# A change to a kernel

A Trainium2 kernel in raw Bass. Each change is traced through the code before it is run; then its result is given, and at the end why.

## The inputs

From the reference program:

~~~python
D_MODEL = 1024
BATCH = 1
SEQ = 1024
DEPTH = 2
CTX_LEN = 256
GRID_W = 64
F32 = jnp.float32
GLA_HEADS = 4
GLA_DK = 64
GLA_DV = 64
GLA_GATE_RANK = 16
GLA_GATE_NORM = 16.0
GLA_CHUNK = 64
DIFF_HEADS = 4
DIFF_DH = 32
DIFF_DV = 2 * DIFF_DH
SWA_HEADS = 8
SWA_KV_HEADS = 2
SWA_Q_PER_KV = SWA_HEADS // SWA_KV_HEADS
SWA_DH = 64
WINDOW = 128
BLOCK = 128
ROPE_BASE = 10000.0
GLA_QK_W = GLA_HEADS * GLA_DK
GLA_V_W = GLA_HEADS * GLA_DV
DIFF_QK_W = DIFF_HEADS * 2 * DIFF_DH
DIFF_V_W = DIFF_HEADS * DIFF_DV
SWA_Q_W = SWA_HEADS * SWA_DH
SWA_KV_W = SWA_KV_HEADS * SWA_DH
IN_SPLITS = (GLA_QK_W, GLA_QK_W, GLA_V_W, GLA_V_W, GLA_GATE_RANK, GLA_GATE_RANK,
             DIFF_QK_W, DIFF_QK_W, DIFF_V_W, SWA_Q_W, SWA_KV_W, SWA_KV_W)
IN_WIDTH = 2 * GLA_QK_W + 2 * GLA_V_W + 2 * GLA_GATE_RANK + 2 * DIFF_QK_W + DIFF_V_W + SWA_Q_W + 2 * SWA_KV_W
MIX_WIDTH = GLA_V_W + DIFF_V_W + SWA_Q_W
FFN_HIDDEN = ((8 * D_MODEL // 3 + 255) // 256) * 256
def setup_inputs(seed: int = 0) -> dict:
    key = jax.random.key(seed)
    ks = jax.random.split(key, 20)
    D = D_MODEL
    def nrm(k, shape, s):
        return jax.random.normal(k, shape, F32) * s
    return {
        'x': nrm(ks[0], (BATCH, SEQ, D), 1.0),
        'c': nrm(ks[1], (BATCH, D), 1.0),
        'ctx': nrm(ks[2], (BATCH, CTX_LEN, D), 1.0),
        'c_ctx': nrm(ks[3], (D,), 1.0),
        'w_ada': nrm(ks[4], (DEPTH, D, 6 * D), 0.5 * D ** -0.5),
        'b_ada': nrm(ks[5], (DEPTH, 6 * D), 0.02),
        'w_in': nrm(ks[6], (DEPTH, D, IN_WIDTH), D ** -0.5),
        'w_gla_gate': nrm(ks[7], (DEPTH, 2, GLA_GATE_RANK, GLA_QK_W), GLA_GATE_RANK ** -0.5),
        'b_gla_gate': nrm(ks[8], (DEPTH, 2, GLA_QK_W), 0.1),
        'gla_norm_g': 1.0 + nrm(ks[9], (DEPTH, GLA_DV), 0.02),
        'diff_lambda': nrm(ks[10], (DEPTH, 4, DIFF_DH), 0.1),
        'diff_norm_g': 1.0 + nrm(ks[11], (DEPTH, DIFF_DV), 0.02),
        'swa_sink': nrm(ks[12], (DEPTH, SWA_HEADS), 0.5),
        'w_out': nrm(ks[13], (DEPTH, MIX_WIDTH, D), MIX_WIDTH ** -0.5 * DN_BETA),
        'ln_g': 1.0 + nrm(ks[14], (DEPTH, 2, D), 0.02),
        'ln_b': nrm(ks[15], (DEPTH, 2, D), 0.02),
        'w_ffn_gate': nrm(ks[16], (DEPTH, D, FFN_HIDDEN), D ** -0.5),
        'w_ffn_up': nrm(ks[17], (DEPTH, D, FFN_HIDDEN), D ** -0.5),
        'w_ffn_down': nrm(ks[18], (DEPTH, FFN_HIDDEN, D), FFN_HIDDEN ** -0.5 * DN_BETA),
    }
def setup_inputs(seed=0):
    import zlib
    import numpy as np
    out = dict(_drawn_inputs(seed))
    spreads = {}
    factors = {'ctx': 5.035,
     'b_ada': 4.993,
     'w_gla_gate': 7.588,
     'b_gla_gate': 8.0,
     'gla_norm_g': 51.24,
     'diff_lambda': 8.0,
     'diff_norm_g': 44.266,
     'swa_sink': 200.0}
    for name, (base, spread) in spreads.items():
        noise = np.random.default_rng([zlib.crc32(name.encode()), seed]).standard_normal(out[name].shape)
        drawn = base * np.exp(spread * noise) if base else spread * noise
        out[name] = __import__('jax').numpy.asarray(drawn.astype(out[name].dtype))
    for name, factor in factors.items():
        out[name] = (out[name] * factor).astype(out[name].dtype)
    return out
~~~

## The kernel

This version passes the check below. Parts that the changes do not touch are left out, as marked.

~~~python
import math
from contextlib import ExitStack
import concourse.bass as bass
import concourse.mybir as mybir
F32 = mybir.dt.float32
F32R = mybir.dt.float32r
I32 = mybir.dt.int32
ALU = mybir.AluOpType
ACT = mybir.ActivationFunctionType
AX = mybir.AxisListType
P = 128
LAYERS = 2
D = 1024
KT = D // P
N_CTX, N_LAT = 256, 1024
T = N_CTX + N_LAT
CTX_TILES, LAT_TILES = N_CTX // P, N_LAT // P
TILES = CTX_TILES + LAT_TILES
BANK = 512
CHUNKS = [(256, 512), (768, 512), (0, 256)]
LAT_CHUNKS = CHUNKS[:2]
# ... lines 22 to 26 left out
T_Z, T_GQ, T_GK, T_GV, T_GO, T_DV, T_SV = 0, 1, 3, 5, 7, 9, 11
T_DQ, T_DK, T_SQ, T_SK = 12, 14, 16, 20
IN_TILES = 21
PLAIN_TILES = 12
HEAD_DQ, HEAD_DK, HEAD_SQ, HEAD_SK = 0, 2 * P, 4 * P, 8 * P
HEAD_ROWS = 9 * P
PAD_T = T + P
GATE_RANK = 16
GATE_NORM = 16.0
CH = 128
NCH = T // CH
# ... lines 38 to 40 left out
SWA_KEYS = N_CTX + 3 * P
EPS = 1e-6
ALPHA = (2.0 * LAYERS) ** 0.25
def peeled(eng, first, end, body):
    body(first, True)
    if end - first > 1:
        with eng.Fori(first + 1, end) as i:
            body(i, False)
def wait_apart(eng, sem, value, passed):
    eng.wait_ge(sem, value)
    eng.sem_inc(passed, 1)
def wait_count(eng, sem, value):
    if not isinstance(value, int) or value > 0:
        eng.wait_ge(sem, value)
class Live:
    def __init__(self, r, units, before):
        self.r, self.units, self.before = r, units, before
# ... lines 58 to 60 left out
def staggered(eng, first, end, units, lag, step, inline=1):
    inline = min(inline, end - first)
# ... lines 63 to 65 left out
    if end > first + inline:
        with eng.Fori(first + inline, end) as i:
            for r in range(units):
                step(i, r, Live(r, units, None))
    for r in range(units, units + lag):
        step(end - 1, r, Live(r, units, (end - 1 - first) * units))
# ... lines 72 to 83 left out
def modulation(nc, t, res):
    with nc.cleanup_on_exit(), ExitStack() as ctx:
# ... lines 86 to 89 left out
        B = sb("ada_b", [2, 4, BANK])
        R = sb("ada_rows", [2, 4, BANK])
        acc = ps("ada_acc", [P, 4, BANK])
# ... lines 93 to 99 left out
        def _(sp):
            sp.dma_start(cT[:, :, :], t["cT"]).then_inc(c_in, 16)
            for n, (l, c) in enumerate(chunks):
# ... lines 103 to 109 left out
        def _(act):
            act.wait_ge(c_in, 16)
            act.activation(cs[:, :, :], cT[:, :, :], ACT.Silu).then_inc(c_silu, 1)
            for n, (l, c) in enumerate(chunks):
# ... lines 114 to 118 left out
        def _(pe):
            pe.wait_ge(c_silu, 1)
            for n in range(len(chunks)):
# ... lines 122 to 124 left out
                for k in range(KT):
                    mm = pe.matmul(acc[0:2, n % 4, :], cs[:, k, :], W[:, n % 4, k, :], start=(k == 0), stop=(k == KT - 1))
                mm.then_inc(product_done, 1)
        @block.vector
        def _(dve):
            for n in range(len(chunks)):
# ... lines 131 to 133 left out
                dve.tensor_tensor(R[:, n % 4, :], acc[0:2, n % 4, :], B[:, n % 4, :], ALU.add).then_inc(row_done, 1)
def norm_tiles(nc, t, res, kind, layer, tiles, last):
    with nc.cleanup_on_exit(), ExitStack() as ctx:
# ... lines 137 to 177 left out
        if chunked:
# ... lines 179 to 181 left out
            acc = ps(nm + "ada_acc", [P, 2, BANK])
# ... lines 183 to 211 left out
        def chunk(i, u):
            if kind == "input" and isinstance(i, int) and i + u // 2 == 0:
                return 1, bass.ds((i * 2 + u) * BANK, BANK)
            return (layer if kind == "input" else layer + 1), bass.ds(i * 2 * BANK + (u + 2) * BANK, BANK)
        def stream(i, u):
            return 0 if isinstance(i, int) and 2 * i + u < CTX_TILES else 1
        def src_rows(i, s):
            if kind == "input" or (attn and layer == 0):
                return t["ctx"][s * P:(s + 1) * P, :] if stream(i, s) == 0 else t["x"][bass.ds(i * 2 * P + (s * P - N_CTX), P), :]
            return t["h_mid" if not attn else "h_next"][bass.ds(i * 2 * P + s * P, P), :]
        def dst_rows(i, u):
            if last:
                return t["out"][bass.ds(i * 2 * P + (u * P - N_CTX), P), :]
            return t["h_mid" if attn else "h_next"][bass.ds(i * 2 * P + u * P, P), :]
        def stagger(eng, step):
            back = SPLIT if modulated else NEXT
            staggered(eng, first_pair, end_pair, 2, back, step, inline=(back + 1) // 2 + (1 if len(streams) == 2 else 0))
        @block.sync
        def _(sp):
# ... lines 231 to 235 left out
            def step(i, r, live):
# ... lines 237 to 249 left out
                if live(0):
                    s = r % 2
                    if attn:
                        wait_count(sp, mix_lo, count(i, r) - 1)
                        sp.dma_start(mix[:, 0, :, :], t["mix"].rearrange("(k p) n -> p k n", p=P)[:, :, bass.ds(i * 2 * P + s * P, P)]).then_inc(mix_in, 16)
# ... lines 255 to 274 left out
        def _(pe):
            if attn:
                pe.wait_ge(wo_lo, KT)
            def step(i, r, live):
# ... lines 279 to 288 left out
                if has_chunk(i, r - MUL, live, MUL):
# ... lines 290 to 293 left out
                    for k in range(KT):
                        mm = pe.matmul(acc[0:2, s, :], res["silu_c"][:, k, :], aW[:, s, k, :], start=(k == 0), stop=(k == KT - 1))
# ... lines 296 to 307 left out
        def _(dve):
            if attn:
                for k in range(KT):
                    dve.wait_ge(wo_hi, k + 1)
                    dve.tensor_tensor(wolo[:, k, :], staging[k % NS], wohi[:, k, :].bitcast(F32), ALU.subtract).then_inc(wo_lo, 1)
# ... lines 313 to 327 left out
            def step(i, r, live):
                if post and live(SUM):
# ... lines 330 to 336 left out
                    else:
                        y = res["y"][:, bass.ds(i * 2 + u, 1), :].rearrange("p a b -> p (a b)")
# ... lines 339 to 357 left out
                if modulated and live(SPLIT):
                    u, s = r - SPLIT, (r - SPLIT) % 2
                    dve.wait_ge(u_done, count(i, u))
                    dve.tensor_copy(uhi[:, :, bass.ds(i * 2 * P + u * P, P)], x[:, s, :].rearrange("p (k n) -> p k n", k=KT)).then_inc(u_hi, 1)
                if modulated and live(NEXT):
                    normalizers(i, r - NEXT, 1)
                if has_chunk(i, r - BIAS, live, BIAS):
# ... lines 365 to 369 left out
                    dve.tensor_tensor(aR[:, s, :], acc[0:2, s, :], aB[:, s, :], ALU.add).then_inc(row_done, 1)
            stagger(dve, step)
        @block.scalar
        def _(act):
            act.wait_ge(eps_set, 1)
            if attn:
                for k in range(KT):
                    act.wait_ge(wo_in[k % NS], 16 * (k // NS + 1))
                    act.copy(wohi[:, k, :], staging[k % NS]).then_inc(wo_hi, 1)
# ... lines 379 to 389 left out
            def step(i, r, live):
                if attn and live(0):
# ... lines 392 to 394 left out
                    act.copy(mhi[:, s, :, :], mix[:, 0, :, :]).then_inc(mix_hi, 1)
# ... lines 396 to 403 left out
                    normalize(i, r - SUM, 0, h)
                if modulated and live(NEXT):
                    normalize(i, r - NEXT, 1, x)
            stagger(act, step)
        @block.gpsimd
        def _(pool):
            pool.memset(eps[:, :], EPS).then_inc(eps_set, 1)
            for st in streams:
                if modulated:
                    for dst, at in ((shift, next_mod[1]), (scale, next_mod[2])):
                        pool.dma_start(dst[:, st, :], t["mod"][next_mod[0], 1 - st, at * D:(at + 1) * D].rearrange("(k p) -> p k", p=P)).then_inc(const_in, 16)
                if post:
                    pool.dma_start(gate[:, st, :], t["mod"][layer, 1 - st:2 - st, gate_at * D:(gate_at + 1) * D].to_broadcast([P, D])).then_inc(const_in, 16)
            if post:
                pool.dma_start(lng[:, :], t["ln_g"][layer, ln_at:ln_at + 1, :].to_broadcast([P, D])).then_inc(const_in, 16)
                pool.dma_start(lnb[:, :], t["ln_b"][layer, ln_at:ln_at + 1, :].to_broadcast([P, D])).then_inc(const_in, 16)
            pool.wait_ge(const_in, const_loads)
            def step(i, r, live):
                if attn and live(0):
                    s = r % 2
                    pool.wait_ge(mix_hi, count(i, r))
                    pool.tensor_tensor(mlo[:, s, :, :], mix[:, 0, :, :], mhi[:, s, :, :].bitcast(F32), ALU.subtract).then_inc(mix_lo, 1)
                if post and live(SUM):
                    u, s = r - SUM, (r - SUM) % 2
                    pool.wait_ge(normed[0], count(i, u))
                    pool.tensor_tensor(h[:, s, :], h[:, s, :], lng[:, :], ALU.mult).then_inc(h_scaled, 1)
                if modulated and live(SPLIT):
                    u, s = r - SPLIT, (r - SPLIT) % 2
                    at = bass.ds(i * 2 * P + u * P, P)
                    pool.wait_ge(u_hi, count(i, u))
                    pool.tensor_tensor(ulo[:, :, at], x[:, s, :].rearrange("p (k n) -> p k n", k=KT), uhi[:, :, at].bitcast(F32), ALU.subtract).then_inc(u_lo, 1)
            stagger(pool, step)
def input_projection(nc, t, res, layer):
    with nc.cleanup_on_exit(), ExitStack() as ctx:
        sb, ps, sem = allocators(nc, ctx, f"in{layer}_")
        nm = f"in{layer}_"
        uhi, ulo = res["uhi"], res["ulo"]
        raw = sb(nm + "raw", [P, 2, D])
        whi = sb(nm + "whi", [P, 2, KT, P], F32R)
        wlo = sb(nm + "wlo", [P, 2, KT, P], F32R)
        stage = sb(nm + "stage", [P, 2, T])
        swap = sb(nm + "swap", [P, 2, N_LAT])
        cos = sb(nm + "cos", [P, 2, N_LAT])
        sin = sb(nm + "sin", [P, 2, N_LAT])
        zero = sb(nm + "zero", [P, P])
        shi = sb(nm + "shi", [P, 2, T], F32R)
        slo = sb(nm + "slo", [P, 2, T], F32R)
        acc = ps(nm + "acc", [P, 2, 3, BANK])
        raw_in = [sem(f"raw_in{s}") for s in range(2)]
        passed = sem("passed")
        rope_in, zero_set, pad_out = sem("rope_in"), sem("zero_set"), sem("pad_out")
        w_hi, w_ready, chunk_done, evacuated = sem("w_hi"), sem("w_ready"), sem("chunk_done"), sem("evacuated")
        swapped, cos_done, sin_done, roped = sem("swapped"), sem("cos_done"), sem("sin_done"), sem("roped")
        out_hi, out_lo = sem("out_hi"), sem("out_lo")
        stored = [sem(f"stored{s}") for s in range(2)]
        stored_hl = [sem(f"stored_hl{s}") for s in range(2)]
# ... lines 460 to 472 stand in the diff
            if tail:
                body(IN_TILES - 1, pairs, 0, False)
        @block.sync
        def _(sp):
            sp.dma_start(cos[:, :, :], t["rope_cos"].rearrange("a p n -> p a n")).then_inc(rope_in, 16)
            sp.dma_start(sin[:, :, :], t["rope_sin"].rearrange("a p n -> p a n")).then_inc(rope_in, 16)
            def body(n, i, s, first):
                if not first:
                    sp.wait_ge(w_ready, n - 1)
                sp.dma_start(raw[:, s, :], t["w_in"][layer][bass.ds(n * P, P), :]).then_inc(raw_in[s], 16)
            each_tile(sp, body)
        @block.gpsimd
        def _(pool):
            pool.memset(zero[:, :], 0.0).then_inc(zero_set, 1)
            pool.wait_ge(zero_set, 1)
            pool.dma_start(t["proj"][T_SV * P:(T_SV + 1) * P, T:PAD_T], zero[:, :]).then_inc(pad_out, 16)
            for part in range(2):
                pool.dma_start(t["heads"][part, HEAD_SK:HEAD_SK + P, T:PAD_T], zero[:, :]).then_inc(pad_out, 16)
            pool.wait_ge(rope_in, 32)
            def split(n, i, s, first):
                pool.wait_ge(w_hi, n + 1)
                pool.tensor_tensor(wlo[:, s, :, :], raw[:, s, :].rearrange("p (k n) -> p k n", k=KT),
                                   whi[:, s, :, :].bitcast(F32), ALU.subtract).then_inc(w_ready, 1)
            each_tile(pool, split)
            pool.wait_ge(pad_out, 48)
        @block.tensor
# ... lines 499 to 511 stand in the diff
            def split(n, i, s, first):
                act.wait_ge(raw_in[s], i * 16 + 16)
                if not first:
# ... lines 515 to 523 stand in the diff
                evacuate(n, s)
                act.wait_ge(evacuated, (n + 1) * NCHK)
                act.dma_start(t["proj"][bass.ds(n * P, P), 0:T], stage[:, s, :]).then_inc(stored[s], 16)
            def finish_rope(n, i, s, first):
                if first:
                    act.wait_ge(stored[s], PLAIN_TILES // 2 * 16)
                else:
                    act.wait_ge(out_lo, n - PLAIN_TILES - 1)
                evacuate(n, s)
                act.wait_ge(out_lo, n - PLAIN_TILES + 1)
                at = bass.ds((n - PLAIN_TILES) * P, P)
                act.dma_start(t["heads"][0, at, 0:T], shi[:, s, :].bitcast(F32)).then_inc(stored_hl[s], 16)
                act.dma_start(t["heads"][1, at, 0:T], slo[:, s, :].bitcast(F32)).then_inc(stored_hl[s], 16)
            split(0, 0, 0, True)
            split(1, 0, 1, True)
            for finish, lo, hi in ((finish_plain, 0, PLAIN_TILES // 2), (finish_rope, PLAIN_TILES // 2, pairs - 1)):
                def two(i, first):
# ... lines 541 to 547 stand in the diff
            finish_rope(2 * pairs, pairs, 0, False)
            for s in range(2):
                act.wait_ge(stored[s], 16 * PLAIN_TILES // 2)
                act.wait_ge(stored_hl[s], 32 * ((IN_TILES - PLAIN_TILES + 1 - s) // 2))
        @block.vector
        def _(dve):
            dve.wait_ge(rope_in, 32)
            def rope(n, i, s, table, first=False):
                m = n - PLAIN_TILES + 1
                x = stage[:, s, N_CTX:T]
                wait_apart(dve, evacuated, (n + 1) * NCHK, passed)
                dve.stream_shuffle(swap[:, s, :], x, MASK).then_inc(swapped, 1)
                dve.wait_ge(swapped, m)
                dve.tensor_tensor(x, x, cos[:, table, :], ALU.mult).then_inc(cos_done, 1)
                dve.tensor_tensor(swap[:, s, :], swap[:, s, :], sin[:, table, :], ALU.mult).then_inc(sin_done, 1)
                dve.wait_ge(cos_done, m)
                dve.wait_ge(sin_done, m)
                dve.tensor_tensor(x, x, swap[:, s, :], ALU.add).then_inc(roped, 1)
                dve.wait_ge(roped, m)
                if not first:
                    dve.wait_ge(stored_hl[s], (i - PLAIN_TILES // 2) * 32)
                dve.tensor_copy(shi[:, s, :], stage[:, s, :]).then_inc(out_hi, 1)
                dve.wait_ge(out_hi, m)
                dve.tensor_tensor(slo[:, s, :], stage[:, s, :], shi[:, s, :].bitcast(F32), ALU.subtract).then_inc(out_lo, 1)
            for s in range(2):
                rope(PLAIN_TILES + s, PLAIN_TILES // 2, s, 0, True)
            for lo, hi, table in ((T_DQ // 2 + 1, T_SQ // 2, 0), (T_SQ // 2, pairs, 1)):
                with dve.Fori(lo, hi) as i:
                    for s in range(2):
                        rope(i * 2 + s, i, s, table)
            rope(IN_TILES - 1, pairs, 0, 1)
def gated_linear_attention(nc, t, res, layer):
    with nc.cleanup_on_exit(), ExitStack() as ctx:
        sb, ps, sem = allocators(nc, ctx, f"gla{layer}_")
        nm = f"gla{layer}_"
        ident = res["ident"]
        FLAT = [(0, 512), (512, 512), (1024, 256)]
        DI = [(d, i) for d in range(2) for i in range(2)]
        q = sb(nm + "q", [P, 2, T])
        k = sb(nm + "k", [P, 2, T])
        vT = sb(nm + "vT", [P, 2, T])
        V = sb(nm + "V", [P, TILES, 2 * P])
        z = sb(nm + "z", [2 * GATE_RANK, T])
        wg = sb(nm + "wg", [2 * GATE_RANK, 2, 2 * P])
        bg = sb(nm + "bg", [P, 2, 2])
        normg = sb(nm + "normg", [P, 1])
        reset = sb(nm + "reset", [P, T])
        B = sb(nm + "B", [P, 4, T])
        Dc = sb(nm + "D", [P, 2, T])
        X = sb(nm + "X", [P, 2, T])
        Qe = sb(nm + "Qe", [P, 4, T])
        KeT = sb(nm + "KeT", [P, 2, NCH, P])
        dec = sb(nm + "dec", [P, 4, NCH])
        S = sb(nm + "S", [P, 4, NCH, P])
        A = sb(nm + "A", [P, 2, 2, NCH, CH])
        masks = sb(nm + "masks", [P, 2 * len(LEVELS) + 1, CH], I32)
        block_mean = sb(nm + "block_mean", [P, P])
        eps = sb(nm + "eps", [P, 1])
        UNIT = ps(nm + "unit", [P, 2, 3 * BANK])
        TR = ps(nm + "tr", [P, 2, BANK])
        load = {n: sem(f"gla_{n}_in") for n in ("q", "k", "v", "z", "w", "b", "mask", "bm", "g", "go")}
        zeroed, wg_zero = sem("zeroed"), sem("wg_zero")
        reset_one, reset_set, q_scaled = sem("reset_one"), sem("reset_set"), sem("q_scaled")
        v_turned, v_copied = sem("v_turned"), sem("v_copied")
        logits, abs_done, exp_of_abs, log_done, min_done, gate_done, scanned = (
            sem("logits"), sem("abs_done"), sem("exp_of_abs"), sem("log_done"), sem("min_done"), sem("gate_done"), sem("scanned"))
        d_done, e_done, x_done, unit_done, copied = sem("d_done"), sem("e_done"), sem("x_done"), sem("unit_done"), sem("copied")
        qe_e, qe_done, ke_turned, ke_copied, dec_done = sem("qe_e"), sem("qe_done"), sem("ke_turned"), sem("ke_copied"), sem("dec_done")
        u_done, state = sem("u_done"), sem("state")
        o_done, o_copied, squared, mean_done, rms_done = sem("o_done"), sem("o_copied"), sem("squared"), sem("mean_done"), sem("rms_done")
        inv_done, silu_done, gate_ready, normed, gated, stored = (
            sem("inv_done"), sem("silu_done"), sem("gate_ready"), sem("normed"), sem("gated"), sem("stored"))
        block = ctx.enter_context(nc.Block())
        NL = len(LEVELS)
        UNITS0 = 4
        NPAIR = 4 * NL
        BORDER = [1, 0] + list(range(NCH - 1, 1, -1))
        ORDER = [list(range(NCH)), BORDER]
        def halves(ap, m):
            return ap.rearrange("p (n h m) -> p n h m", h=2, m=m)
        def min_steps(g):
            per = [4, 4, 1]
            return (g // 3) * (NCH - 1) + sum(per[:g % 3 + 1])
        proj = t["proj"]
        @block.sync
        def _(sp):
            sp.dma_start(z[:, :], proj[T_Z * P:T_Z * P + 2 * GATE_RANK, 0:T]).then_inc(load["z"], 16)
            sp.wait_ge(wg_zero, 1)
            for d in range(2):
                sp.dma_start(wg[d * GATE_RANK:(d + 1) * GATE_RANK, d, :], t["w_gate"][layer, d]).then_inc(load["w"], 16)
                sp.dma_start(bg[:, d, :], t["b_gate"][layer, d:d + 1, :].rearrange("a (i p) -> p (a i)", p=P)).then_inc(load["b"], 16)
            sp.dma_start(k[:, :, :], proj[T_GK * P:(T_GK + 2) * P, 0:T].rearrange("(i p) n -> p i n", p=P)).then_inc(load["k"], 16)
            sp.dma_start(q[:, :, :], proj[T_GQ * P:(T_GQ + 2) * P, 0:T].rearrange("(i p) n -> p i n", p=P)).then_inc(load["q"], 16)
            sp.dma_start(masks[:, :, :], t["gla_masks"]).then_inc(load["mask"], 16)
            sp.dma_start(vT[:, :, :], proj[T_GV * P:(T_GV + 2) * P, 0:T].rearrange("(i p) n -> p i n", p=P)).then_inc(load["v"], 16)
# ... lines 643 to 646 left out
            sp.dma_start(vT[:, :, :], proj[T_GO * P:(T_GO + 2) * P, 0:T].rearrange("(i p) n -> p i n", p=P)).then_inc(load["go"], 16)
            for i in range(2):
                sp.wait_ge(gated, i + 1)
                sp.dma_start(t["mix"][i * P:(i + 1) * P, :], X[:, i, :]).then_inc(stored, 16)
            sp.wait_ge(stored, 32)
        @block.gpsimd
        def _(pool):
# ... lines 654 to 672 left out
            for j, (d, i) in enumerate(DI):
# ... lines 674 to 679 left out
        def _(pe):
            pe.wait_ge(load["z"], 16)
            pe.wait_ge(load["w"], 32)
            for n, (d, i) in enumerate(DI):
# ... lines 684 to 686 left out
                for t0, tn in FLAT:
                    mm = pe.matmul(UNIT[:, n % 2, t0:t0 + tn], wg[:, d, i * P:(i + 1) * P], z[:, t0:t0 + tn], start=True, stop=True)
# ... lines 689 to 724 left out
            for j, (d, i) in enumerate(DI):
# ... lines 726 to 733 left out
                for c0 in range(0, len(order), 4):
                    if g >= 2:
                        pe.wait_ge(state, 2 * min_steps(g - 2))
                    for a, c in enumerate(order[c0:c0 + 4]):
# ... lines 738 to 753 left out
            for i in range(2):
                pe.wait_ge(squared, i + 1)
                pe.wait_ge(o_copied, i + 1)
                for t0, tn in FLAT:
                    mm = pe.matmul(UNIT[:, i, t0:t0 + tn], block_mean[:, :], Dc[:, i, t0:t0 + tn], start=True, stop=True)
                mm.then_inc(mean_done, 1)
        @block.scalar
        def _(act):
            act.wait_ge(load["b"], 32)
            for n, (d, i) in enumerate(DI):
# ... lines 764 to 773 left out
            for i in range(2):
                for c0 in range(0, TILES, 4):
                    n = min(4, TILES - c0)
                    act.wait_ge(v_turned, g + 1)
                    act.copy(V[:, c0:c0 + n, i * P:(i + 1) * P], TR[:, g % 2, 0:n * P].rearrange("p (c f) -> p c f", f=P)).then_inc(v_copied, 1)
# ... lines 779 to 782 left out
            for j, (d, i) in enumerate(DI):
                end = B[:, j, :].rearrange("p (c n) -> p c n", n=CH)[:, :, CH - 1 if d == 0 else 0]
                act.activation(dec[:, j, :], end, ACT.Exp, scale=1.0 / GATE_NORM).then_inc(dec_done, 1)
            act.wait_ge(unit_done, UNITS0)
            for j in range(4):
# ... lines 788 to 791 left out
                act.copy(KeT[:, j % 2, :, :], UNIT[:, j % 2, 0:T].rearrange("p (c f) -> p c f", f=P)).then_inc(ke_copied, 1)
# ... lines 793 to 795 left out
            for i in range(2):
                act.wait_ge(o_done, i + 1)
                act.copy(X[:, i, :], UNIT[:, i, 0:T]).then_inc(o_copied, 1)
# ... lines 799 to 803 left out
        def _(dve):
# ... lines 805 to 809 left out
            for n, (d, i) in enumerate(DI):
# ... lines 811 to 816 left out
                dve.tensor_tensor(X[:, n % 2, :], B[:, n, :], Dc[:, n % 2, :], ALU.subtract).then_inc(gate_done, 1)
# ... lines 818 to 827 left out
            def distances(n):
# ... lines 829 to 835 left out
                lo, hi = (0, 1) if d == 0 else (1, 0)
                dve.tensor_tensor(x[:, :, lo, :], mid, b[:, :, lo, :], ALU.subtract).then_inc(d_done, 1)
                dve.tensor_tensor(x[:, :, hi, :], b[:, :, hi, :], mid, ALU.subtract).then_inc(d_done, 1)
# ... lines 839 to 855 left out
            for j, (d, i) in enumerate(DI):
                dve.wait_ge(x_done, 2 * (NPAIR - 1) + 2 + max(0, j - 1))
                b = B[:, j, :].rearrange("p (c n) -> p c n", n=CH)
                end = (b[:, :, CH - 1:CH] if d == 0 else b[:, :, 0:1]).to_broadcast([P, NCH, CH])
                dve.tensor_tensor(Dc[:, j % 2, :].rearrange("p (c n) -> p c n", n=CH), end, b, ALU.subtract).then_inc(d_done, 1)
            dve.wait_ge(dec_done, 4)
            g, n = 0, 0
            for j, (d, i) in enumerate(DI):
# ... lines 864 to 876 left out
            for j, (d, i) in enumerate(DI):
# ... lines 878 to 890 left out
def sliding_window_attention(nc, t, res, layer, tiles):
    with nc.cleanup_on_exit(), ExitStack() as ctx:
# ... lines 893 to 899 left out
        groups = [(b, tile, g) for b, tile in enumerate(tiles) for g in range(2)]
# ... lines 901 to 933 left out
        stored = [sem(f"stored{s}") for s in range(2)]
        block = ctx.enter_context(nc.Block())
        VG = [(0, 4), (4, 4), (8, 3)]
        LOCAL = N_CTX + 256
        heads = t["heads"]
# ... lines 939 to 945 left out
        def _(sp):
            for half in range(2):
                rows = slice(64 * half, 64 * half + 64)
                sp.dma_start(khh[rows, :, :].bitcast(F32), heads[0, HEAD_SK:HEAD_SK + P, :].rearrange("(g p) n -> p g n", p=64)).then_inc(k_in, 16)
                sp.dma_start(kll[rows, :, :].bitcast(F32), heads[1, HEAD_SK:HEAD_SK + P, :].rearrange("(g p) n -> p g n", p=64)).then_inc(k_in, 16)
            for b, tile in enumerate(tiles):
                if b >= 2:
                    sp.wait_ge(scores, (b - 1) * H)
                for part in range(2):
                    sp.dma_start(qhl[64 * part:64 * part + 64, b % 2, :, :].bitcast(F32),
                                 heads[part, HEAD_SQ:HEAD_SQ + 4 * P, tile * P:(tile + 1) * P].rearrange("(a p) n -> p a n", p=64)).then_inc(tile_in[b % 2], 16)
        @block.gpsimd
        def _(pool):
            pool.dma_start(vT[:, :], t["proj"][T_SV * P:(T_SV + 1) * P, :]).then_inc(v_in, 16)
# ... lines 960 to 967 left out
        def _(pe):
            pe.wait_ge(v_in, 16)
            for g, (a, n) in enumerate(VG):
# ... lines 971 to 976 left out
            def score(n, j):
# ... lines 978 to 985 left out
                mm = pe.matmul(SC[:, u % 2, 256:512], st, khh[:, g, 0:N_CTX], start=True, stop=False)
                if keys_of(n) > N_CTX:
                    pe.matmul(SC[:, u % 2, 512:896], st, khh[:, g, local], start=True, stop=False)
                mm = pe.matmul(SC[:, u % 2, 256:512], st, kll[:, g, 0:N_CTX], start=False, stop=True)
                if keys_of(n) > N_CTX:
# ... lines 991 to 1027 left out
        def _(act):
            for g, (a, n) in enumerate(VG):
                act.wait_ge(v_turned, g + 1)
                act.copy(Vhl[:, a:a + n, :, 0, :], TR[:, g % 2, 0:n * P].rearrange("p (c g f) -> p c g f", g=2, f=SWA_DH)).then_inc(v_hi, 1)
# ... lines 1032 to 1040 left out
            def high(m, c):
# ... lines 1042 to 1045 left out
                act.copy(phi[:, x % PTS, :], TR[:, x % 2, :]).then_inc(hi_done, 1)
            def output_low(m):
# ... lines 1048 to 1050 left out
                act.copy(olo[:, m % 2, :], O[64:128, m % 2, :]).then_inc(olo_done, 1)
            def store(m):
# ... lines 1053 to 1055 left out
                act.dma_start(t["mix"][rows, tile * P:(tile + 1) * P].rearrange("(j p) n -> p j n", p=64),
                              oT[:, m % 2, :].rearrange("p (j n) -> p j n", j=J)).then_inc(stored[m % 2], 16)
# ... lines 1058 to 1072 left out
            for s in range(2):
                act.wait_ge(stored[s], 16 * ((NG + 1 - s) // 2))
        @block.vector
        def _(dve):
            dve.wait_ge(sink_in, 16)
            dve.tensor_scalar(nsink[:, :], sink[:, :], -1.0, None, ALU.mult).then_inc(nsink_done, 1)
            for g, (a, n) in enumerate(VG):
                dve.wait_ge(v_hi, g + 1)
                dve.tensor_tensor(Vhl[:, a:a + n, :, 1, :], TR[:, g % 2, 0:n * P].rearrange("p (c g f) -> p c g f", g=2, f=SWA_DH),
                                  Vhl[:, a:a + n, :, 0, :].bitcast(F32), ALU.subtract).then_inc(v_lo, 1)
# ... lines 1083 to 1105 left out
            def low(m, c):
                x = first_turn[m] + c
                dve.wait_ge(hi_done, x + 1)
                dve.tensor_tensor(plo[:, x % PTS, :], TR[:, x % 2, :], phi[:, x % PTS, :].bitcast(F32), ALU.subtract).then_inc(lo_done, 1)
            def output(m):
                dve.wait_ge(olo_done, m + 1)
                if m >= 2:
                    dve.wait_ge(stored[m % 2], 16 * (m // 2))
# ... lines 1114 to 1130 left out
def differential_attention(nc, t, res, layer, tiles):
    with nc.cleanup_on_exit(), ExitStack() as ctx:
# ... lines 1133 to 1143 left out
        t0, tn = tiles[0] * P, len(tiles) * P
# ... lines 1145 to 1177 left out
        sq_done, mean_done, rms_done, inv_done, normed, stored = (
            sem("sq_done"), sem("mean_done"), sem("rms_done"), sem("inv_done"), sem("normed"), sem("stored"))
# ... lines 1180 to 1190 left out
        def stagger(eng, step):
            if first_pair < first_latent:
                staggered(eng, first_pair, first_latent, UN, LAG, step)
            staggered(eng, first_latent, end_pair, UN, LAG, step)
        @block.sync
        def _(sp):
            heads = t["heads"]
            for j, part in enumerate((0, 1, 0)):
                sp.dma_start(ks[32 * j:32 * j + 32, :, :].bitcast(F32), heads[part, HEAD_DK:HEAD_DK + 2 * P, 0:T].rearrange("(a p) n -> p a n", p=32)).then_inc(k_in, 16)
            def body(i, first):
                for s in range(2):
                    if not first:
                        sp.wait_ge(scores, 2 * (done(i, s * H + H - 1) - UN))
                    for j, part in enumerate((0, 0, 1)):
                        sp.dma_start(qs[32 * j:32 * j + 32, s, :, :].bitcast(F32),
                                     heads[part, HEAD_DQ:HEAD_DQ + 2 * P, bass.ds(i * 2 * P + s * P, P)].rearrange("(a p) n -> p a n", p=32)).then_inc(q_in[s], 16)
            peeled(sp, first_pair, end_pair, body)
            for i in range(2):
                sp.wait_ge(normed, i + 1)
                sp.dma_start(t["mix"][(2 + i) * P:(3 + i) * P, t0:t0 + tn], oT[:, i, t0:t0 + tn]).then_inc(stored, 16)
            sp.wait_ge(stored, 32)
        @block.tensor
        def _(pe):
            pe.wait_ge(const_in, 80)
            for g, (i, a, n) in enumerate(VG):
# ... lines 1216 to 1227 left out
            def step(i, r, live):
                if live(0):
# ... lines 1230 to 1232 left out
                    for c in range(2):
                        wait_count(pe, exp_done, 2 * (done(i, r) - 1) + c - 1)
                        for a, n in KEYCH[:1 if is_ctx(i) else 3]:
                            n = min(n, N_CTX) if is_ctx(i) else n
# ... lines 1237 to 1262 left out
            for i in range(2):
                pe.wait_ge(sq_done, i + 1)
                for a, n in KEYCH:
                    n = min(n, tn - a)
# ... lines 1267 to 1270 left out
        def _(act):
            for g, (i, a, n) in enumerate(VG):
                act.wait_ge(v_turned, g + 1)
                act.copy(V[:, a:a + n, i * P:(i + 1) * P], TR[:, g % 2, 0:n * P].rearrange("p (c f) -> p c f", f=P)).then_inc(v_copied, 1)
# ... lines 1275 to 1277 left out
            def step(i, r, live):
# ... lines 1279 to 1285 left out
                def take(u, g):
# ... lines 1287 to 1290 left out
                    act.copy(WT[:, u % 2, a * P:(a + n) * P], TR[:, g % 2, 0:n * P]).then_inc(copied[g], 1)
# ... lines 1292 to 1303 left out
            for i in range(2):
                act.activation(E[:, 0, i, 0:tn], oT[:, i, t0:t0 + tn], ACT.Square).then_inc(sq_done, 1)
            for i in range(2):
                act.wait_ge(mean_done, i + 1)
                act.activation(E[:, 1, i, 0:tn], SC[:, i, 0:tn], ACT.Sqrt, bias=eps[:, 0:1]).then_inc(rms_done, 1)
        @block.gpsimd
        def _(pool):
            pool.dma_start(vT[:, :, :], t["proj"][T_DV * P:(T_DV + 2) * P, 0:T].rearrange("(i p) n -> p i n", p=P)).then_inc(const_in, 16)
# ... lines 1312 to 1329 left out
        def _(dve):
# ... lines 1331 to 1337 left out
            dve.tensor_tensor(ldiff[:, :], lexp[:, 1:2], lexp[:, 0:1], ALU.subtract).then_inc(lam, 1)
# ... lines 1339 to 1341 left out
            def step(i, r, live):
# ... lines 1343 to 1361 left out
                if live(3):
# ... lines 1363 to 1365 left out
                    dve.tensor_copy(oT[rows, h // 2, bass.ds(i * 2 * P + u // H * P, P)], TR[rows, 1, 0:P]).then_inc(o_done, 1)
            stagger(dve, step)
            for i in range(2):
                o = oT[:, i, t0:t0 + tn]
                dve.wait_ge(rms_done, i + 1)
                dve.reciprocal(E[:, 1, i, 0:tn], E[:, 1, i, 0:tn]).then_inc(inv_done, 1)
                dve.wait_ge(inv_done, i + 1)
                dve.scalar_tensor_tensor(o, o, g1[:, 0:1], E[:, 1, i, 0:tn], ALU.mult, ALU.mult).then_inc(normed, 1)
def swiglu(nc, t, res, layer, chunks):
    with nc.cleanup_on_exit(), ExitStack() as ctx:
# ... lines 1376 to 1379 left out
        order = [tt for t0, tn in chunks for tt in range(t0 // P, (t0 + tn) // P)]
        chunk_of = {tt: c for c, (t0, tn) in enumerate(chunks) for tt in range(t0 // P, (t0 + tn) // P)}
# ... lines 1382 to 1391 left out
        ACC = ps(nm + "acc", [P, 2, BANK])
# ... lines 1393 to 1399 left out
        def grouped(eng, body):
            body(0, True, False)
            with eng.Fori(1, G - 1) as g:
                body(g, False, False)
            body(G - 1, False, True)
        @block.sync
        def _(sp):
            def body(g, first, last):
                for j in range(6):
                    if not (first and j < 3):
                        sp.wait_ge(w_ready, g * 6 + j - 2)
                    sp.dma_start(raw[:, j % 3, :], t["w_ffn"][layer][bass.ds(g * 6 * P + j * P, P), :]).then_inc(raw_in[j % 3], 16)
            grouped(sp, body)
        def release(eng, g, j):
            if j == 0:
                eng.wait_ge(up_done, g * 2 * NC)
            elif j in (1, 2):
                eng.wait_ge(y_done, g * NY)
            elif j == 3:
                eng.wait_ge(gate_done, g * 2 * NC + NC)
            elif j == 4:
                eng.wait_ge(up_done, g * 2 * NC + NC)
            else:
                eng.wait_ge(gate_done, g * 2 * NC + 2 * NC)
        @block.scalar
        def _(act):
            def split(g, j, reused=True):
# ... lines 1427 to 1429 left out
                act.copy(whi[:, j % 3, :], raw[:, j % 3, :]).then_inc(w_hi, 1)
            def silu(g, f, first):
                for c, (t0, tn) in enumerate(chunks):
# ... lines 1433 to 1436 left out
                    act.activation(sg[:, c, 0:tn], GT[:, c, 0:tn], ACT.Silu).then_inc(silu_done, 1)
            def body(g, first, last):
                silu(g, 0, first)
                split(g, 3)
                split(g, 4)
                silu(g, 1, first)
                split(g, 5)
                if not last:
                    for j in range(3):
                        split(g + 1, j)
            for j in range(3):
                split(0, j, False)
            grouped(act, body)
        @block.gpsimd
        def _(pool):
            pool.memset(Y[:, :, :], 0.0).then_inc(y_zero, 1)
            def split(g, j):
                pool.wait_ge(w_hi, g * 6 + j + 1)
                pool.tensor_tensor(wlo[:, j % 3, :], raw[:, j % 3, :], whi[:, j % 3, :].bitcast(F32), ALU.subtract).then_inc(w_ready, 1)
            def hidden(g, f):
                for c, (t0, tn) in enumerate(chunks):
                    n = g * 2 * NC + f * NC + c + 1
                    wait_apart(pool, mul_done, n, passed)
                    pool.tensor_copy(hhi[:, f, t0:t0 + tn], hf[:, c, 0:tn]).then_inc(hid_hi, 1)
                    pool.wait_ge(hid_hi, n)
                    pool.tensor_tensor(hlo[:, f, t0:t0 + tn], hf[:, c, 0:tn], hhi[:, f, t0:t0 + tn].bitcast(F32), ALU.subtract).then_inc(hid_ready, 1)
            def body(g, first, last):
                split(g, 3)
                hidden(g, 0)
                split(g, 4)
                split(g, 5)
                hidden(g, 1)
                if not last:
                    for j in range(3):
                        split(g + 1, j)
            for j in range(3):
                split(0, j)
            grouped(pool, body)
        @block.tensor
        def _(pe):
            def body(g, first, last):
                for f in range(2):
                    for which, (bank, done, freed) in enumerate(((GT, gate_done, silu_done), (UP, up_done, mul_done))):
                        j = 2 * f + which
                        w = [x[:, j % 3, :].rearrange("p (k n) -> p k n", k=KT) for x in (whi, wlo)]
                        pe.wait_ge(w_ready, g * 6 + j + 1)
                        for c, (t0, tn) in enumerate(chunks):
                            if not (first and f == 0):
                                pe.wait_ge(freed, g * 2 * NC + f * NC + c + 1 - NC)
                            for k in range(KT):
                                mm = product(pe, bank[:, c, 0:tn], w[0][:, k, :], w[1][:, k, :],
                                             uhi[:, k, t0:t0 + tn], ulo[:, k, t0:t0 + tn], k == 0, k == KT - 1)
                            mm.then_inc(done, 1)
                pe.wait_ge(w_ready, g * 6 + 6)
                for n, tt in enumerate(order):
                    pe.wait_ge(hid_ready, g * 2 * NC + NC + chunk_of[tt] + 1)
                    for half in range(2):
                        if not (first and n == 0):
                            pe.wait_ge(y_added, g * NY + 2 * n + half - 1)
                        cols, rows = slice(half * BANK, (half + 1) * BANK), slice(tt * P, (tt + 1) * P)
                        for f in range(2):
                            s = (4 + f) % 3
                            mm = product(pe, ACC[:, half, :], hhi[:, f, rows], hlo[:, f, rows],
                                         whi[:, s, cols], wlo[:, s, cols], f == 0, f == 1)
                        mm.then_inc(y_done, 1)
            grouped(pe, body)
        @block.vector
        def _(dve):
            dve.wait_ge(y_zero, 1)
            def body(g, first, last):
                for f in range(2):
                    for c, (t0, tn) in enumerate(chunks):
                        n = g * 2 * NC + f * NC + c + 1
                        dve.wait_ge(silu_done, n)
                        dve.wait_ge(up_done, n)
                        if not (first and f == 0):
                            dve.wait_ge(hid_ready, n - NC)
                        dve.tensor_tensor(hf[:, c, 0:tn], UP[:, c, 0:tn], sg[:, c, 0:tn], ALU.mult).then_inc(mul_done, 1)
                for n, tt in enumerate(order):
                    for half in range(2):
                        cols = slice(half * BANK, (half + 1) * BANK)
                        dve.wait_ge(y_done, g * NY + 2 * n + half + 1)
                        dve.tensor_tensor(Y[:, tt, cols], ACC[:, half, :], Y[:, tt, cols], ALU.add).then_inc(y_added, 1)
            grouped(dve, body)
def build(nc, t):
    with ExitStack() as outer:
# ... lines 1523 to 1537 left out
        for layer in range(LAYERS):
            last = layer == LAYERS - 1
# ... lines 1540 to 1548 left out
            with ExitStack() as ctx:
                operand(ctx, f"second{layer}")
                norm_tiles(nc, t, res, "attention", layer, tiles, False)
                with ExitStack() as inner:
                    res["y"] = inner.enter_context(nc.sbuf_tensor(f"y{layer}", [P, TILES, D], F32))
                    swiglu(nc, t, res, layer, LAT_CHUNKS if last else CHUNKS)
# ... lines 1555 to 1557 left out
def constants():
# ... lines 1559 to 1569 left out
    for which, dim in enumerate((DIFF_DH, SWA_DH)):
# ... lines 1571 to 1588 left out
    left, right = bias[:, :, N_CTX:N_CTX + P], bias[:, :, N_CTX + 2 * P:]
# ... lines 1590 to 1595 left out
def kernel(x, c, ctx, c_ctx, w_ada, b_ada, w_in, w_gla_gate, b_gla_gate, gla_norm_g, diff_lambda,
# ... lines 1597 to 1603 left out
    at = np.cumsum([0, 256, 256, 256, 256, 16, 16, 256, 256, 256, 512, 128, 128])
    gq, gk, gv, go, z, _, dq, dk, dv, sq, sk, sv = [np.arange(a, b) for a, b in zip(at[:-1], at[1:])]
    z = np.arange(at[4], at[4] + P)
# ... lines 1607 to 1610 left out
    groups = [tiled(np.asarray(w)).reshape(LAYERS, FFN_GROUPS, 2, P, D) for w in (w_ffn_gate, w_ffn_up)]
    down = np.asarray(w_ffn_down).reshape(LAYERS, FFN_GROUPS, 2, P, D)
    stream = np.stack([groups[0][:, :, 0], groups[1][:, :, 0], groups[0][:, :, 1], groups[1][:, :, 1],
                       down[:, :, 0], down[:, :, 1]], axis=2)
    arrays = {
# ... lines 1616 to 1622 left out
        "w_ffn": stream.reshape(LAYERS, FFN_GROUPS * 6 * P, D),
# ... lines 1624 to 1628 left out
    for name, shape in (("mod", (LAYERS, 2, ADA)), ("proj", (IN_TILES * P, PAD_T)), ("mix", (D, T)), ("h_mid", (T, D)), ("h_next", (T, D))):
        t[name] = nc.dram_tensor(name + "_scratch", shape, F32, kind="Internal").ap()
    t["heads"] = nc.dram_tensor("heads_scratch", (2, HEAD_ROWS, PAD_T), F32, kind="Internal").ap()
# ... lines 1632 to 1635 left out
~~~

## The check

Each version is built for the chip and then run in the instruction-level simulator with its race detector on. The run must end, and the outputs must be finite and agree with the reference within bounds. A version can fail by a data race, a semaphore race, a deadlock, NaN or inf, wrong values, a read of memory that it has not written, or a refusal by the build. The simulator fills memory that was never written with NaN and refuses most reads of bytes that still belong to an earlier tile.

## Change 1, to the kernel above

~~~diff
--- before.py
+++ after.py
@@ -460,13 +460,25 @@
         NCHK = len(CHUNKS)
         block = ctx.enter_context(nc.Block())
         pairs = IN_TILES // 2
+        queries = {T_GQ, T_GQ + 1, T_GO, T_GO + 1, T_DQ, T_DQ + 1} | set(range(T_SQ, T_SK))
+        unrolled = layer == LAYERS - 1
+        def chunks_of(n):
+            return LAT_CHUNKS if unrolled and n in queries else CHUNKS
+        def counts(n, c):
+            return NCHK - c if c == len(chunks_of(n)) - 1 else 1
+        def through(eng, first, end, body):
+            if unrolled:
+                for i in range(first, end):
+                    body(i, i == first)
+            else:
+                peeled(eng, first, end, body)
         MASK = list(range(16, 32)) + list(range(16))
         def each_tile(eng, body, pairs_from=0, pairs_to=pairs, tail=True):
             def two(i, first):
                 for s in range(2):
                     body(i * 2 + s, i, s, first and pairs_from == 0)
             if pairs_from == 0:
-                peeled(eng, 0, pairs_to, two)
+                through(eng, 0, pairs_to, two)
             else:
                 with eng.Fori(pairs_from, pairs_to) as i:
                     two(i, False)
@@ -499,13 +511,13 @@
         def _(pe):
             def body(n, i, s, first):
                 pe.wait_ge(w_ready, n + 1)
-                for c, (t0, tn) in enumerate(CHUNKS):
+                for c, (t0, tn) in enumerate(chunks_of(n)):
                     if not first:
                         pe.wait_ge(evacuated, (n - 2) * NCHK + c + 1)
                     for k in range(KT):
                         mm = product(pe, acc[:, s, c, 0:tn], whi[:, s, k, :], wlo[:, s, k, :],
                                      uhi[:, k, t0:t0 + tn], ulo[:, k, t0:t0 + tn], k == 0, k == KT - 1)
-                    mm.then_inc(chunk_done, 1)
+                    mm.then_inc(chunk_done, counts(n, c))
             each_tile(pe, body)
         @block.scalar
         def _(act):
@@ -515,9 +527,9 @@
                     act.wait_ge(chunk_done, (n - 1) * NCHK)
                 act.copy(whi[:, s, :, :], raw[:, s, :].rearrange("p (k n) -> p k n", k=KT)).then_inc(w_hi, 1)
             def evacuate(n, s):
-                for c, (t0, tn) in enumerate(CHUNKS):
+                for c, (t0, tn) in enumerate(chunks_of(n)):
                     act.wait_ge(chunk_done, n * NCHK + c + 1)
-                    act.copy(stage[:, s, t0:t0 + tn], acc[:, s, c, 0:tn]).then_inc(evacuated, 1)
+                    act.copy(stage[:, s, t0:t0 + tn], acc[:, s, c, 0:tn]).then_inc(evacuated, counts(n, c))
             def finish_plain(n, i, s, first):
                 if not first:
                     act.wait_ge(stored[s], i * 16)
@@ -541,7 +553,7 @@
                     for s in range(2):
                         finish(i * 2 + s, i, s, first)
                         split(i * 2 + s + 2, i + 1, s, False)
-                peeled(act, lo, hi, two)
+                through(act, lo, hi, two)
             finish_rope(2 * pairs - 2, pairs - 1, 0, False)
             split(2 * pairs, pairs, 0, False)
             finish_rope(2 * pairs - 1, pairs - 1, 1, False)
~~~

### Trace

1. The diff by hunk.
 - Hunk 1 adds `queries`, `unrolled`, `chunks_of`, `counts` and `through`. `each_tile` now calls `through`, which is a Python loop in the last layer and `peeled` otherwise.
 - Hunk 2 (PE) covers the chunk loop over `acc[:, s, c, 0:tn]`, the wait on `evacuated`, and the increment of `chunk_done` by `counts(n, c)`.
 - Hunk 3 (ScalarE) covers `evacuate`, which writes `stage[:, s, t0:t0+tn]` and increments `evacuated` by `counts(n, c)`.
 - Hunk 4 makes ScalarE's `two` loops go through `through`.

2. Does layer 0 still work with a loop register for `n`? There `unrolled` is False. `LAT_CHUNKS if unrolled and n in queries else CHUNKS` stops at `unrolled`, so the set is never asked about a register. `counts(n, c)` compares c with 2: c=0 and c=1 give 1, and c=2 gives 3-2=1. `through` calls `peeled`. Layer 0 has the same counts as before.

3. Which tiles are short in layer 1? `queries` = {1, 2, 7, 8, 12, 13, 16, 17, 18, 19}. For these the chunks are (256,512) and (768,512), so context columns 0:256 are neither computed nor evacuated. For c=0 the count is 1. For c=1 it is 3-1=2. Each tile still adds 3 to `chunk_done` and 3 to `evacuated`.

4. Can the totals strand a wait? Tile 0 is full: `chunk_done` goes 1, 2, 3. Tile 1 is short: 4, then 6. ScalarE waits for 1*3+1=4 and 1*3+2=5; the 6 satisfies the second. `split` for n=3 waits `(n - 1) * NCHK` = 6, reached only when tile 1's last matmul group has finished. The last tile, n=20, is full: 61, 62, 63, and ScalarE waits for the same values. No wait exceeds a reachable value.

5. Can the jump release a PSUM bank early? PE for tile 3 (full, slot 1) waits `(n - 2) * NCHK + c + 1` = 4, 5, 6 on `evacuated`. Tile 1's evacuations make it 4 and then 6. The wait for 5 is met by the 6, after the copy from bank c=1 is done. The wait for 6 guards bank c=2, which tile 1 did not use; its last reader in slot 1 is earlier still. For tile 18, whose predecessor in the slot, 16, is short, the waits are 49 and 50, against increments to 49 and 51. Each bank is released only after its own reader. All increments of one semaphore come from one engine, so no different engines' increments can meet one wait.

6. Is an increment of 2 legal? The Trainium skill's overview says DMA semaphores rise by 16 and compute semaphores by 1. Here a matmul and a ScalarE copy rise by 2. The printed code shows no check of the builder for this, so it stays a modest doubt and not a finding.

7. Do the integer loops alter the peeled structure? In ScalarE, `through(act, 0, 6, two)` passes first=True at i=0, and `through(act, 6, 9, two)` passes it at i=6, exactly as `peeled` does. `finish_rope` at i=6 waits `stored[s]` for 96, and at n=14 waits `out_lo` for 1. `sp.wait_ge(w_ready, n - 1)` at n=2 is 1. VectorE keeps its `Fori`, and waits `(n + 1) * NCHK` on `evacuated`; with n=12 that is 39, which the short tile 12 still reaches. The control flow lines up.

8. Who writes the context columns that are still read whole? `finish_plain` ends with `act.dma_start(t["proj"][bass.ds(n * P, P), 0:T], stage[:, s, :])`, all 1280 columns. The slots are followed in layer 1.
 - n=0, s=0: full, so `stage[:, 0, 0:1280]` is written before its store.
 - n=1, s=1: tile 1 is T_GQ, a query. `evacuate(1, 1)` writes `stage[:, 1, 256:768]` and `stage[:, 1, 768:1280]` only. The store then reads `stage[:, 1, 0:1280]`.
 `stage` is a fresh `sb(nm + "stage", [P, 2, T])` of this call, under name in1_stage. Its printed writers are `evacuate` on ScalarE and `rope` on VectorE; the latter starts at n=12 and writes only `stage[:, s, N_CTX:T]`. No memset touches it: Pool's memset is of `zero`. So columns 0:256 of slot 1, 1024 bytes on each of 128 partitions, are read at n=1 before anybody has written them in this tensor. The first writer is tile 3 (T_GK), later.

9. Do later short tiles suffer the same? Tile 2 (s=0) stores tile 0's context columns. Tiles 7 and 8 store those of tiles 5 and 6. Tiles 12 and 13 find those of tiles 10 and 11 (T_DV and its neighbour, full tiles). VectorE's `tensor_copy(shi[:, s, :], stage[:, s, :])` therefore sees written, stale but finite bytes. Only n=1 precedes any full tile in its slot.

10. Would the stale columns reach the answer? GLA loads q with `0:T`, and context fills chunks 0 and 1 of 128 exactly. Queries feed their own token's output; state comes from keys and values. In the last layer the projected queries of context appear meant to be unused, though the lines that decide the consumed tiles are partly left out. So wrong final values are not implied. The question is the read itself: those SBUF bytes are either untouched and hold NaN, or were last owned by an earlier tensor whose scope was closed. The check refuses a read of either, before any consumer decides whether the value matters.

11. Is that store otherwise ordered? `act.wait_ge(evacuated, (n + 1) * NCHK)` at n=1 waits for 6, after the second copy. Ordering is complete for the columns written; a wait cannot supply columns that no instruction wrote.

12. Weighing. Counting, bank reuse and loop peeling close. The increment of 2 is a doubt without a deciding line. The store of tile 1 from slot 1 reads `stage[:, 1, 0:256]` before its first write on every schedule, ahead of all later consumers. The forecast is a refused read of unwritten or formerly owned bytes. What remains for a pass is that the simulator lets finite leftovers through into columns whose results are discarded.

Verdict before the run: it reads memory that it has not written, or goes out of bounds (chance of passing: 30 in 100).

### Result

The version read memory that it had not written, or went out of bounds.

~~~text
RuntimeError: Attempt to read data for sbuf tensor in1_stage (id: 148) accessed memory that's potentially conflicting with
  - y0 (line 1565, 
~~~

## Trying a fix

Step 8 found this fault: tile 1's store reads the unwritten columns 0:256 of `stage[:, 1, :]`. The message names that tensor, in1_stage (id 148), and an earlier owner, y0 (line 1565); it is cut there. The store must start where the tile's chunks start.

~~~diff
--- before.py
+++ after.py
@@ -536,5 +536,6 @@
                 evacuate(n, s)
                 act.wait_ge(evacuated, (n + 1) * NCHK)
-                act.dma_start(t["proj"][bass.ds(n * P, P), 0:T], stage[:, s, :]).then_inc(stored[s], 16)
+                begin = min(t0 for t0, tn in chunks_of(n))
+                act.dma_start(t["proj"][bass.ds(n * P, P), begin:T], stage[:, s, begin:T]).then_inc(stored[s], 16)
             def finish_rope(n, i, s, first):
                 if first:
~~~

Full tiles still store from 0, short ones from 256, exactly the columns evacuated; each store still adds 16. Slots 0 and 1 hold written context columns from tiles 10 and 11 before VectorE reads them whole. Layer 1 now loads layer 0's finite context queries from `proj`. The remaining risk is a left-out consumer that uses those context results, or a later fault hidden by this stop; both seem small. Chance of passing: 87 in 100.

The patched version passed the check.

The run confirms that the check accepts the store from `begin`; it does not prove the hunks singly, and the patched version was not run on a chip. The patch cures the fault, adds no wait and gives up no part of the change. The forecast's "context queries" is too narrow: the short tiles of `T_GO` also keep layer 0's columns in `proj`. Taking `T_GQ` out of `queries` would mend it too, at the cost of computing tile 1 whole.

## Why change 1 failed

The rule comes from the check: most reads of bytes that no instruction has written in this tensor, and that still belong to an earlier one, are refused, this store's among them, whether or not a consumer needs the values. Before the change, the chunk `(0, 256)`, evacuated for every tile, protected this store. On a chip the leftover would probably be finite data, of `y0` or of a later tensor in those bytes, so likely only the checker objects; some consuming lines are left out, and this is not run.

The trace in hindsight. Step 8 decided it. Two details are false. Step 5 says of bank c=2 "its last reader in slot 1 is earlier still"; before tile 3, slot 1 held only tile 1, so that bank had no reader in this call. Step 9 calls tiles 10 and 11 "T_DV and its neighbour"; `T_DV` is 9, so they are its second tile and `T_SV`, both full. Neither alters the finding. Step 6's doubt over an increment of 2 is settled for build and simulator, since the patched version keeps `counts`; on a chip it stays open. Step 10 rested partly on left-out lines.

To carry over. When a change shortens the columns computed for some tiles, compare every later whole-width read of the staging buffer with the columns written, starting with the first tile to use each slot.
